# A change to a kernel

A Trainium2 kernel in raw Bass. Each change is traced through the code before it is run; then its result is given, and at the end why.

## The inputs

From the reference program:

~~~python
D_MODEL = 1024
BATCH = 1
SEQ = 512
DEPTH = 1
HEAD_DIM = 64
A_GROUPS = ((128, 1), (512, 4), (2048, 16))
A_HEADS = 4
B_Q_HEADS = 8
B_KV_HEADS = 2
B_GROUP = B_Q_HEADS // B_KV_HEADS
B_WINDOW = 128
C_HEADS = 4
X_HEADS = 4
MEM_LEN = 256
D_FF = -(-8 * D_MODEL // (3 * 256)) * 256
NUM_BUCKETS = 32
MAX_DISTANCE = 2048
BLOCK = 128
N_A_BIAS = len(A_GROUPS) * A_HEADS
N_BIAS_HEADS = N_A_BIAS + B_Q_HEADS
FGATE_BIAS = 3.0
NEG_INF = -1e30
LN_EPS = 1e-5
ALPHA = (2 * DEPTH) ** 0.25
BETA = (8 * DEPTH) ** -0.25
IN_SPLITS = (
    len(A_GROUPS) * A_HEADS * HEAD_DIM,
    len(A_GROUPS) * A_HEADS * HEAD_DIM,
    len(A_GROUPS) * A_HEADS * HEAD_DIM,
    B_Q_HEADS * HEAD_DIM,
    B_KV_HEADS * HEAD_DIM,
    B_KV_HEADS * HEAD_DIM,
    C_HEADS * HEAD_DIM,
    C_HEADS * HEAD_DIM,
    C_HEADS * HEAD_DIM,
    C_HEADS,
    3 * D_MODEL,
)
IN_WIDTH = sum(IN_SPLITS)
SPLIT_POINTS = [int(p) for p in np.cumsum(IN_SPLITS)[:-1]]
~~~

The reference program's inputs, by name, type and shape:

~~~text
x: float32 [1, 512, 1024]
mem: float32 [1, 256, 1024]
w_in: float32 [1, 1024, 6916]
b_in: float32 [1, 6916]
attn_sinks: float32 [1, 8]
w_branch_a: float32 [1, 256, 1024]
w_branch_b: float32 [1, 512, 1024]
w_branch_c: float32 [1, 256, 1024]
w_mix_out: float32 [1, 1024, 1024]
ln1_g: float32 [1, 1024]
ln1_b: float32 [1, 1024]
w_xq: float32 [1, 1024, 256]
w_xkv: float32 [1, 1024, 512]
w_xo: float32 [1, 256, 1024]
ln2_g: float32 [1, 1024]
ln2_b: float32 [1, 1024]
w_ffn_in: float32 [1, 1024, 5632]
w_ffn_out: float32 [1, 2816, 1024]
ln3_g: float32 [1, 1024]
ln3_b: float32 [1, 1024]
rel_bias: float32 [32, 20]
~~~

## The kernel

This version passes the check below. Parts that the changes do not touch are left out, as marked.

~~~python
from contextlib import ExitStack
import numpy as np
import concourse.bass as bass
from concourse import mybir
from concourse.alu_op_type import AluOpType as ALU
F32 = mybir.dt.float32
F32R = mybir.dt.float32r
BF16 = mybir.dt.bfloat16
ACT = mybir.ActivationFunctionType
P = 128
D = 1024
SEQ = 512
# ... lines 13 to 18 left out
D_FF = 2816
N_BIAS = N_G * N_AH + N_BH
N_BUCKETS, MAX_DIST = 32, 2048
ALPHA = 2.0 ** 0.25
LN_EPS = 1e-5
SCALE = DH ** -0.5
MASK = -1e30
HUGE = 3e38
QA, KA, VA0 = 0, 768, 1536
QB, KB, VB0 = 2304, 2816, 2944
QC, KC, VC0 = 3072, 3328, 3584
GATES = 3844
IN_W = GATES + 3 * D
VBC_N = 128 + 256 + 4
# ... lines 33 to 39 stand in the diff
PAD_LINE = 488
HOLD_SMALL = 320
N_TAB_A = 3 * (P // ROW_COPIES)
N_TAB_ALL = N_TAB_A + P // ROW_COPIES
def t5_bucket(dist):
    exact = N_BUCKETS // 2
    safe = np.maximum(dist, exact).astype(np.float32)
    large = exact + (np.log(safe / exact) / np.log(MAX_DIST / exact) * (N_BUCKETS - exact)).astype(np.int32)
    return np.where(dist < exact, dist, np.minimum(large, N_BUCKETS - 1)).astype(np.int32)
def table_constants():
    d1 = 2 * P - 1 - np.arange(SEG1)
    d4 = P - 1 - np.arange(SEG4)
    dist = np.concatenate([d1, 4 * d4, 4 * d4])
    bucket = t5_bucket(np.maximum(dist, 0))
# ... lines 54 to 65 left out
PV0 = 4
PQA = 6
PVBC = 18
# ... lines 69 to 78 left out
N_PAIR = D // 256
# ... lines 80 to 93 left out
def products_in_order():
    order = []
    for n in range(N_BLOCK):
        order.append(("P1", n))
        if n:
            order.append(("P4", n - 1))
        order.append(("P5", n))
        if n:
            order.append(("P3", n - 1))
        order += [("P6", n), ("P2", n), ("P7", n)]
    return order + [("P4", N_BLOCK - 1), ("P3", N_BLOCK - 1)]
PRODUCT = {key: m for m, key in enumerate(products_in_order())}
LAST = N_BLOCK - 1
N_FIRST = 8
N_DEEP = 4
T_FIRST = FF_T - N_TAIL
OUT_PRODUCTS = ["P1", "P5", "P6", "P2", "P7", "P3", "P4"]
BANK_ORDER = [0, 2, 4, 6, 5, 7, 1, 3]
# ... lines 112 to 118 stand in the diff
            order.append(("P4", n - 1))
        order.append(("P5", n))
# ... lines 121 to 127 stand in the diff
            order.append(("P1", n))
            if inner:
                order.append(("P4", n - 1))
            order.append(("P5", n))
            if inner:
                order.append(("P3", n - 1))
            order += [("P6", n), ("P2", n), ("P7", n)]
        n = 3 * i - 1
        order += [("K0", 2 * i), ("K4", 2 * i), ("P4", n), ("P3", n), ("K0", 2 * i + 1), ("K4", 2 * i + 1)]
    return order
GATE_OP = {key: m for m, key in enumerate(gate_products_in_order())}
N_GATE_OPS = len(GATE_OP)
N_GATE_BLOCK = 3 * (N_PAIR - 1)
GATE_HALVES = (N_HEAD_BLOCK // 2 + (N_GATE_BLOCK + 1) // 2, N_HEAD_BLOCK // 2 + N_GATE_BLOCK // 2)
# ... lines 142 to 172 left out
        for at, kind, b0, first in ((1, "A1", 896, True), (3, "A2", 1408, False)):
# ... lines 174 to 211 left out
def front_for_splitters():
    order, split = [], PVBC
    for i, (what, n) in enumerate(FRONT):
        nxt = n if what == "piece" else min(m for w, m in FRONT[i:] if w == "piece")
        if what != "back" and nxt + 1 > split:
            split = nxt + 1
            order.append(("split", split))
        order.append((what, n))
    return order
# ... lines 221 to 223 left out
        first = 2 * j - 7 if j < 8 else C_SCORES_AT[j - 8]
# ... lines 225 to 227 left out
def build_layer(nc, A, out):
    JOBS = make_jobs() + make_cross_jobs()
# ... lines 230 to 252 left out
    for n, (j, g) in enumerate(group_list):
        kind, h, first, last = JOBS[j][1][g][2:]
# ... lines 255 to 260 left out
        if last:
# ... lines 262 to 283 left out
    with ExitStack() as ctx:
# ... lines 285 to 472 left out
        seg_ps, seg_ready, seg_out, table_in = sem("seg_ps"), sem("seg_ready"), sem("seg_out"), sem("table_in")
# ... lines 474 to 516 left out
        g_hi, g_lo, g_prod = sem("g_hi"), sem("g_lo"), sem("g_prod")
# ... lines 518 to 591 left out
        def left_operand(kind, part):
# ... lines 593 to 595 left out
            if kind == "P2":
# ... lines 597 to 604 left out
        def right_operand(kind, n):
            if kind == "P1":
                return w_quarter(n, 0, 0)
            if kind == "P2":
# ... lines 609 to 646 left out
        def gate_left(kind, n, part):
# ... lines 648 to 650 left out
            if kind == "P2":
# ... lines 652 to 666 left out
        def gate_right(kind, n):
# ... lines 668 to 674 left out
            return gate_quarter(n, *{"P1": (0, 0), "P2": (1, 0), "P3": (1, 1), "P7": (0, 1)}[kind])
        def block_no(n):
            return n + N_HEAD_BLOCK
        def loads_before(n):
            return (n + N_HEAD_BLOCK) // 2 + 1
# ... lines 680 to 697 left out
        def h_left(kind, part):
# ... lines 699 to 702 left out
            if kind == "P2":
# ... lines 704 to 713 left out
        def out_right(kind, k):
            if kind in ("P5", "P6", "P4"):
                return out_t(0 if kind == "P5" else 1, k)
            row, col = {"P1": (0, 0), "P2": (1, 0), "P3": (1, 1), "P7": (0, 1)}[kind]
# ... lines 718 to 720 left out
        OUT_BANKS = {"P1": (0, 2), "P2": (0, 2), "P5": (5, 7), "P3": (1, 3), "P6": (4, 6), "P7": (4, 6), "P4": (4, 6)}
        def pieces_counted(p):
            return PVBC - PQA + 1 if p == PVBC else 1
# ... lines 724 to 745 left out
        def raw_piece(p):
# ... lines 747 to 751 left out
            if PVBC <= p < PQB:
# ... lines 753 to 758 left out
        def is_tile_piece(p):
            return PQA <= p < PVBC or PQB <= p < PM or PKX <= p < PVX or PF <= p < PO
# ... lines 761 to 768 left out
        def chunk_loads(c):
# ... lines 770 to 772 left out
            if p < PV0:
# ... lines 774 to 777 left out
            if p < PVBC:
# ... lines 779 to 806 left out
        for c in range(CO + FF_PAIR):
            if CO + N_FIRST // 2 <= c < CO + T_FIRST // 2:
                continue
            if PQA // 2 <= c < PVBC // 2:
# ... lines 811 to 817 left out
        def _(sp):
# ... lines 819 to 827 left out
            def load(c):
                if PVBC // 2 <= c < PVBC // 2 + 2:
                    sp.wait_ge(g_lo, GATE_OP["P3", c - PVBC // 2 - 2] + 1)
# ... lines 831 to 847 left out
            def tables(tab, rows, h0, nh, width, cols):
                for a in range(0, P, ROW_COPIES):
                    src = bass.AP(rows, h0 * ROW_COPIES * width + P - 1 - a,
                                  [[width - 1, ROW_COPIES], [ROW_COPIES * width, nh], [1, cols]])
                    sp.dma_start(tab[a:a + ROW_COPIES, h0:h0 + nh, :], src).then_inc(table_in, 16)
            def head_weights(c):
                n = c - PVBC // 2
                if n < 2 - N_HEAD_BLOCK:
                    sp.wait_ge(lo_done, last_piece(c - 2) + 1)
                else:
                    sp.wait_ge(g_lo, GATE_OP["P3", n - 2] + 1)
                k8 = raw[c % 2][:, :].rearrange("p (k c) -> p k c", k=KT)
                n0 = 256 * block_no(n)
                sp.dma_start(k8[:, 0:4, :], w_in[:, 0:4, n0:n0 + 256]).then_inc(gate_half[c % 2], 16)
                sp.dma_start(k8[:, 4:8, :], w_in[:, 4:8, n0:n0 + 256]).then_inc(gate_in[c % 2], 16)
            for c in range(2, CG):
                if PQA // 2 <= c < PVBC // 2:
                    head_weights(c)
                else:
                    load(c)
                if c == TAB_A_AFTER:
# ... lines 869 to 874 stand in the diff
                    tables(tab1, rows1, N_AH, N_BH, SEG1, 256)
                if c == 3:
                    sp.dma_start(memt_raw[:, :, :], A["memt"].rearrange("(k p) m -> p k m", p=P)).then_inc(mem_in, 16)
            for q in range(4):
                sp.wait_ge(lo_done, PG + 2 * q - 2)
                k8 = raw[q % 2][:, :].rearrange("p (k c) -> p k c", k=KT)
                if q < 3:
                    n0 = GATES + q * D
                    sp.dma_start(k8, w_in[:, :, n0:n0 + 256]).then_inc(raw_in[q % 2], 16)
                else:
                    for w, (k0, k1) in zip(w_br, ((0, 2), (2, 6), (6, 8))):
                        sp.dma_start(k8[:, k0:k1, :], w[:, :, 0:256]).then_inc(raw_in[1], 16)
            def branch_weights(i):
                if i > 1:
                    sp.wait_ge(g_lo, GATE_OP["K4", 2 * i - 1] + 1)
                for w, (k0, k1) in zip(w_br, ((0, 2), (2, 6), (6, 8))):
                    sp.dma_start(branch_w[:, k0:k1, :], w[:, :, i * 256:(i + 1) * 256]).then_inc(branch_in, 16)
            for i in range(1, N_PAIR):
                for n in range(3 * i - 3, 3 * i):
# ... lines 894 to 897 left out
                    else:
                        if n % 3 == 2:
                            branch_weights(i)
                        sp.wait_ge(g_lo, GATE_OP["P3", n - 2] + 1)
# ... lines 902 to 906 left out
            sp.wait_ge(g_lo, GATE_OP["P3", N_GATE_BLOCK - 2] + 1)
            load(CM + 1)
            sp.wait_ge(g_lo, GATE_OP["P3", N_GATE_BLOCK - 1] + 1)
            load(CM)
            sp.wait_ge(g_prod, GATE_OP["P6", N_GATE_BLOCK - 1] + 1)
# ... lines 912 to 972 left out
        def _(pool):
# ... lines 974 to 1009 left out
            def gate_weight_sums(n):
                pool.wait_ge(gate_half[raw_of(n)], 16 * loads_before(n))
                if n > -N_HEAD_BLOCK:
                    pool.wait_ge(g_t2_done, block_no(n))
                    pool.wait_ge(g_lo, GATE_OP["P5", n - 1] + 1)
                pool.tensor_tensor(g_t1[:, :, :], gate_quarter(n, 0, 1), gate_quarter(n, 0, 0), ALU.subtract).then_inc(g_t1_done, 1)
            pool.wait_ge(rel_ready, 3)
            gate_weight_sums(-N_HEAD_BLOCK)
# ... lines 1018 to 1023 left out
            for n in range(1 - N_HEAD_BLOCK, 0):
# ... lines 1025 to 1082 left out
        def _(act):
            def split(p):
                c = chunk_of(p)
                act.wait_ge(raw_in[c % 2], arrive_at[c])
                if p == PO:
                    act.wait_ge(prod_done, PRODUCT["P5", LAST] + 1)
                elif PO < p < PO + 3:
                    act.wait_ge(prod_done, PRODUCT["P7", LAST] + 1 if p == PO + 1 else len(PRODUCT))
                elif p == PO + T_FIRST:
                    act.wait_ge(out_prod, out_op("P6", N_DEEP))
                elif p == PO + T_FIRST + 1:
                    act.wait_ge(right_lo, out_op("P5", N_DEEP))
                elif p == PO + T_FIRST + 2:
                    act.wait_ge(piece_done, counted(PO + N_FIRST - 1) + 1)
                elif p == PO + T_FIRST + 3:
                    act.wait_ge(right_lo, out_op("P1", N_DEEP))
# ... lines 1099 to 1105 stand in the diff
                act.copy(hi, src).then_inc(hi_done, pieces_counted(p))
            def turn_drain(n, count):
                t, hf = n // 2, n % 2
                act.wait_ge(turned, count + 1 - KT)
                act.copy(xt_hi[:, 4 * hf:4 * hf + 4, t * P:(t + 1) * P],
                         ps[:, 2 * t + hf, :].rearrange("p (k c) -> p k c", k=4)).then_inc(turn_hi, 1)
            def first_split(k):
                act.wait_ge(first_in[k] if k < 3 else raw_in[0], 16)
                cols = slice(512 * (k % 2), 512 * (k % 2) + 512)
                act.copy(w_hi[1 - k // 2][:, cols], raw[0][:, 512 * k:512 * k + 512]).then_inc((first_hi, hi_done)[k % 2], 1)
            def x_split(k):
                act.wait_ge(x_in[k if k < 4 else k // 2 + 2], 16)
                act.copy(xt_hi[:, k, :], xt_raw[:, k, :]).then_inc(turn_hi, 1)
            def exps(j, b):
# ... lines 1120 to 1170 left out
            def gate_round(kind, n):
                m = GATE_OP[kind, n]
                if kind in ("K0", "K4"):
                    act.wait_ge(branch_in, 48 * (n // 2))
                elif kind == "P1":
                    act.wait_ge(gate_half[raw_of(n)], 16 * loads_before(n))
                elif kind in ("P2", "P3"):
                    act.wait_ge(gate_in[raw_of(n)], 16 * loads_before(n))
                else:
                    act.wait_ge({"P5": g_t1_done, "P6": g_t2_done, "P7": g_t3_done, "P4": g_t4_done}[kind], block_no(n) + 1)
                first = m - GATE_OP["P1", 0] if n >= 0 else m
                if first >= 4 or first < 0:
                    act.wait_ge(g_prod, m - 3)
                elif n < 0:
                    act.wait_ge(piece_done, PQA - 1 if first < 2 else PQA)
                else:
                    act.wait_ge(piece_done, PG + 7 if first < 2 else PG + 8)
                act.copy(gate_slot(n, m, 0), gate_right(kind, n)).then_inc(g_hi, 1)
            def gate_seed(n):
                act.wait_ge(g_prod, GATE_OP["P1", n] + 1)
                if n >= 0 and n % 3 == 0:
                    act.wait_ge(merged_even, n // 3 + 1)
                elif n == 1:
                    act.wait_ge(merged_odd, 1)
                act.copy(gate_c(n), gate_a(n)).then_inc(g_seed, 1)
            def gate_u2(n):
                act.wait_ge(g_prod, GATE_OP["P6", n] + 1)
                if 2 - N_HEAD_BLOCK <= n < 0:
                    act.wait_ge(proj_out, PQA + 2 * (block_no(n) - 1))
                act.copy(gate_held(n)[:, LO], gate_c(n)).then_inc(g_u2, 1)
            def gate_u3(n):
                act.wait_ge(g_prod, GATE_OP["P7", n] + 1)
                act.copy(gate_held(n)[:, HI], gate_c(n)).then_inc(g_u3, 1)
            def head_left(n):
                act.wait_ge(g_prod, GATE_OP["P2", n] + 1)
                head_out(n, LO, gate_a(n))
            def head_right(n):
                act.wait_ge(g_prod, GATE_OP["P4", n] + 1)
                head_out(n, HI, gate_c(n))
            def head_out(n, cols, src):
                p = 2 * block_no(n)
                dst = qk[:, p, cols]
                if p % 6 >= 2:
                    rows = slice(cols.start // 4, cols.stop // 4)
                    dst = qk[:, p, :].rearrange("p (s i) -> p s i", s=4)[:, :, rows]
                    src = src.rearrange("p (i s) -> p s i", s=4)
                if p < T_KA:
                    act.activation(dst, src, ACT.Identity, bias=bias_q[:, p:p + 1], scale=SCALE).then_inc(sig_left, 1)
                else:
                    act.activation(dst, src, ACT.Identity, bias=bias_t[:, p:p + 1]).then_inc(sig_left, 1)
# ... lines 1221 to 1228 stand in the diff
                        gate_round("P6", n)
                        head_right(n - 1)
                    gate_round("P2", n)
                    if first:
# ... lines 1233 to 1243 stand in the diff
                        if first:
# ... lines 1245 to 1261 stand in the diff
                        split(n)
                elif what == "scores":
                    for b in range(len(JOBS[n][0])):
                        exps(n, b)
                        if (n, b) == (N_AH - 1, 1):
                            split(AMID_SCORES)
                elif what == "piece":
                    if n == 22:
                        act.wait_ge(abs_ready, 1)
                        act.activation(fl[:, 1, :, :], fl[:, 0, :, :], ACT.Exp).then_inc(act_f, 1)
                        act.wait_ge(act_f, 1)
                        act.activation(fl[:, 2, :, :], fl[:, 1, :, :], ACT.Ln, bias=1.0).then_inc(act_f, 1)
                elif what == "turns":
# ... lines 1275 to 1308 left out
            def sigmoid_left(n):
                i, br = n // 3 + 1, n % 3
                act.wait_ge(g_prod, GATE_OP["P2", n] + 1)
                act.wait_ge(merged_even, i)
                sigmoid(sg[:, 2 * br, LO], gate_a(n), i, br, 0).then_inc(sig_left, 1)
            def sigmoid_right(n):
                i, br = n // 3 + 1, n % 3
                act.wait_ge(g_prod, GATE_OP["P4", n] + 1)
# ... lines 1317 to 1326 left out
            def gate_first(n):
                gate_round("P2", n)
                gate_seed(n)
                gate_round("P7", n)
                gate_u2(n)
                gate_round("P1", n + 1)
                gate_round("P4", n)
                sigmoid_left(n)
                gate_round("P5", n + 1)
                gate_u3(n)
                merged_round(2 * (n // 3) + 1)
            def gate_inner(n, last):
                i = n // 3 + 1
                gate_round("P3", n - 1)
                gate_seed(n)
                gate_round("P6", n)
                sigmoid_right(n - 1)
                gate_round("P2", n)
                gate_round("P7", n)
                gate_u2(n)
                if last:
                    gate_round("K0", 2 * i)
                    gate_round("K4", 2 * i)
                else:
                    gate_round("P1", n + 1)
                gate_round("P4", n)
                sigmoid_second(n - 1)
                sigmoid_left(n)
                if not last:
                    gate_round("P5", n + 1)
                    gate_u3(n)
            def gate_tail(i):
                n = 3 * i - 1
                gate_u3(n)
                gate_round("P3", n)
                gate_round("K0", 2 * i + 1)
                gate_round("K4", 2 * i + 1)
                sigmoid_right(n)
                if i < N_PAIR - 1:
                    gate_round("P1", n + 1)
                    gate_round("P5", n + 1)
                sigmoid_second(n)
                merged_round(2 * i)
                if i < N_PAIR - 1:
                    gate_round("P6", n + 1)
                else:
                    act.wait_ge(g_prod, GATE_OP["K0", 2 * i + 1] + 1)
# ... lines 1374 to 1387 left out
            gate_round("P1", 0)
            gate_round("P5", 0)
            merged_round(0)
            gate_round("P6", 0)
# ... lines 1392 to 1396 left out
            act.wait_ge(g_prod, N_GATE_OPS)
# ... lines 1398 to 1474 left out
            def op_round(kind, n):
# ... lines 1476 to 1480 left out
                elif kind in ("P2", "P3"):
# ... lines 1482 to 1504 left out
            def silu_left(n):
                act.wait_ge(prod_done, PRODUCT["P2", n] + 1)
# ... lines 1507 to 1525 left out
            def ffn_block(n):
# ... lines 1527 to 1538 left out
                op_round("P2", n)
# ... lines 1540 to 1585 left out
            def out_round(kind, k):
                m = out_op(kind, k)
                if kind in ("P1", "P2", "P3"):
                    act.wait_ge(wide_in[{"P1": (0, 0), "P2": (1, 0), "P3": (1, 1)}[kind]], 16 if kind == "P2" else 32)
# ... lines 1590 to 1624 left out
        def _(dve):
# ... lines 1626 to 1632 left out
            def rest_of(p):
                dve.wait_ge(hi_done, counted(p) + 1)
                src, hi, lo = raw_piece(p)
                dve.tensor_tensor(lo, src, f32(hi), ALU.subtract).then_inc(lo_done, pieces_counted(p))
# ... lines 1637 to 1658 left out
            def drain_piece(p):
                if p == PV0 + 1:
                    dve.wait_ge(piece_done, p + 1)
                    for b in range(2):
                        dve.tensor_tensor(va[:, 2 * b:2 * b + 2, 0:256], ps[:, b, :].rearrange("p (t c) -> p t c", t=2),
                                          bv[:, 0:256].unsqueeze(1).broadcast_to([P, 2, 256]), ALU.add).then_inc(proj_out, 1)
                elif p == PV12 + 3:
                    dve.wait_ge(piece_done, p + 1)
                    for t in range(TT):
                        dve.tensor_tensor(va[:, t, 256:768], ps[:, 2 + t, :], bv[:, 256:768], ALU.add).then_inc(proj_out, 1)
                elif p == PVBC + 3:
                    dve.wait_ge(piece_done, p + 1)
                    for t in (3, 0, 1, 2):
                        dve.tensor_tensor(vbc[:, t, :], ps[:, 4 + t, 0:VBC_N], bv[:, 768:768 + VBC_N], ALU.add).then_inc(proj_out, 1)
                    dve.wait_ge(proj_out, 18 + 4)
                    dve.scalar_tensor_tensor(out=fl[:, 0, :, :], in0=vbc[:, :, 384:388], scalar=-1.0,
                                             in1=vbc[:, :, 384:388], op0=ALU.mult, op1=ALU.min).then_inc(abs_ready, 1)
                elif PQB <= p < PG:
                    n = p - PQB
                    dve.wait_ge(piece_done, p + 1)
                    bank = 4 + (n + 3) % 4
                    if n == 4:
                        dve.wait_ge(score_ps, bank_index[(N_AH - 1, 3)] + 1)
                        for kv in range(2):
                            for hf in range(2):
                                ins = dve.tensor_scalar(qk[64 * hf:64 * hf + 64, T_KB + kv, :], ps[64 * kv:64 * kv + 64, bank, :],
                                                        bias_t[64 * kv:64 * kv + 64, 22:23], None, ALU.add)
                        ins.then_inc(proj_out, 1)
                    elif n < 7:
                        tile, col = (T_QB + n, 18 + n) if n < 4 else (T_QC + n - 5, 24 + n - 5)
                        dve.tensor_scalar(qk[:, tile, :], ps[:, bank, :], bias_t[:, col:col + 1], SCALE,
                                          ALU.add, ALU.mult).then_inc(proj_out, 1)
                    else:
                        dve.tensor_scalar(qk[:, T_KC + n - 7, :], ps[:, bank, :], bias_t[:, 26 + n - 7:27 + n - 7], None,
                                          ALU.add).then_inc(proj_out, 1)
# ... lines 1694 to 1770 left out
            rest_of(2)
            x_rest(6)
            x_rest(7)
            rest_of(3)
            def gate_op_rest(kind, n):
                m = GATE_OP[kind, n]
                dve.wait_ge(g_hi, m + 1)
                dve.tensor_tensor(gate_slot(n, m, 1), gate_right(kind, n), f32(gate_slot(n, m, 0)), ALU.subtract).then_inc(g_lo, 1)
            def gate_t23(n):
                dve.wait_ge(g_t1_done, block_no(n) + 1)
                dve.wait_ge(gate_in[raw_of(n)], 16 * loads_before(n))
                if n not in (0, -N_HEAD_BLOCK):
                    dve.wait_ge(g_lo, GATE_OP["P4", n - 1] + 1)
                dve.tensor_tensor(second_sum(n), gate_quarter(n, 1, 1), g_t1[:, :, :], ALU.subtract).then_inc(g_t2_done, 1)
                dve.tensor_tensor(gate_quarter(n, 0, 1), gate_quarter(n, 1, 1), gate_quarter(n, 0, 1),
                                  ALU.subtract).then_inc(g_t3_done, 1)
            def gate_t4(n):
                dve.wait_ge(g_lo, GATE_OP["P6", n] + 1)
# ... lines 1789 to 1794 stand in the diff
                dve.wait_ge(g_u2, block_no(n) + 1)
                dve.tensor_tensor(gate_held(n)[:, LO], gate_b(n), gate_held(n)[:, LO], ALU.add).then_inc(g_c12, 1)
            def head_second(n):
                p = 2 * block_no(n) + 1
                dve.wait_ge(g_c22, block_no(n) + 1)
                dve.wait_ge(g_c12, block_no(n) + 1)
                dve.wait_ge(sig_left, 2 * block_no(n) + 2)
                dst, src = qk[:, p, :], gate_held(n)
                if p % 6 >= 2:
                    dst = dst.rearrange("p (s i) -> p s i", s=4)
                    src = src.rearrange("p (i s) -> p s i", s=4)
                if p < T_KA:
                    dve.tensor_scalar(dst, src, bias_t[:, p:p + 1], SCALE, ALU.add, ALU.mult).then_inc(proj_out, 2)
                else:
                    dve.tensor_scalar(dst, src, bias_t[:, p:p + 1], None, ALU.add).then_inc(proj_out, 2)
            def head_blocks():
                gate_op_rest("P1", -N_HEAD_BLOCK)
# ... lines 1812 to 1819 stand in the diff
                        gate_t23(n)
                        gate_op_rest("P6", n)
                    gate_op_rest("P2", n)
                    gate_op_rest("P7", n)
# ... lines 1824 to 1833 stand in the diff
                    if n < 4 - N_HEAD_BLOCK:
                        dve.wait_ge(mem_hi, block_no(n) + 1)
# ... lines 1836 to 1843 stand in the diff
                dve.wait_ge(seg_ps, 2)
                dve.tensor_tensor(seg_row[:, 0:SEG_CUT], ps[0:N_BIAS, 7, 0:SEG_CUT], seg_mask[:, 0:SEG_CUT], ALU.add).then_inc(seg_ready, 1)
                dve.tensor_tensor(seg_row[:, SEG_CUT:SEG_N], ps[0:N_BIAS, 6, 0:SEG_N - SEG_CUT], seg_mask[:, SEG_CUT:SEG_N],
                                  ALU.add).then_inc(seg_ready, 1)
                link(dve.tensor_scalar(neg_sink[:, :], sink[:, :], -1.0, None, ALU.mult))
            dve.wait_ge(turn_lo, KT)
            dve.tensor_tensor(A_22, A_21, A_22, ALU.add).then_inc(gx_sum, 1)
            dve.wait_ge(gx_sum, 1)
            dve.tensor_tensor(A_21, A_11, A_21, ALU.subtract).then_inc(gx_sum, 1)
            dve.wait_ge(gx_sum, 2)
            dve.tensor_tensor(A_11, A_22, A_11, ALU.subtract).then_inc(gx_sum, 1)
            dve.wait_ge(gx_sum, 3)
            dve.tensor_tensor(A_12, A_12, A_11, ALU.subtract).then_inc(gx_sum, 1)
            dve.wait_ge(small_in, 16 * 6)
            dve.tensor_scalar(bias_q, bias_t[:, 0:6], SCALE, None, ALU.mult).then_inc(gx_whole, 1)
            rest_of(PV0)
            for j in (1, 2):
# ... lines 1861 to 1874 stand in the diff
                    rest_of(n)
                elif what == "scores":
                    scores_out(n)
                elif what == "turns":
                    pt_drain(n + 1)
                elif what == "piece":
                    drain_piece(n)
                    if n == 28:
                        dve.wait_ge(factor_ready, 2)
                        scale_probs(0)
                    if n == 23:
                        dve.wait_ge(act_f, 2)
                        dve.scalar_tensor_tensor(out=logf[:, :, :], in0=vbc[:, :, 384:388], scalar=0.0, in1=fl[:, 2, :, :],
                                                 op0=ALU.min, op1=ALU.subtract).then_inc(dve_step, 1)
# ... lines 1889 to 1942 left out
            dve.wait_ge(table_in, 16 * N_TAB_ALL)
            for i in range(N_GROUP_PAIRS):
                if i + 1 < N_GROUP_PAIRS:
                    pt_drain(2 * i + 3)
                if i == 0:
                    rest_of(PG + 1)
# ... lines 1949 to 1960 left out
            def merge_times(i, b, br):
                f = 2 * i + b
                if br == 0:
# ... lines 1964 to 1966 left out
                    else:
                        dve.wait_ge(g_prod, GATE_OP["K4", f] + 1)
# ... lines 1969 to 1991 left out
            def gate_first(n):
# ... lines 1993 to 1995 left out
                gate_op_rest("P2", n)
                gate_op_rest("P7", n)
                merge_times(i, 1, 2)
                gate_t4(n)
                gate_op_rest("P1", n + 1)
                gate_op_rest("P4", n)
                merge_add(i, 1, 1)
                merge_add(i, 1, 2)
                gate_op_rest("P5", n + 1)
                merge_rest(2 * i + 1)
            def gate_inner(n, last):
                i = n // 3 + 1
                gate_c22(n - 1)
                gate_op_rest("P3", n - 1)
                gate_t23(n)
                gate_op_rest("P6", n)
                gate_op_rest("P2", n)
                gate_op_rest("P7", n)
                gate_t4(n)
                gate_c12(n - 1)
                if last:
                    gate_op_rest("K0", 2 * i)
                    gate_op_rest("K4", 2 * i)
                else:
                    gate_op_rest("P1", n + 1)
                gate_op_rest("P4", n)
                if not last:
                    gate_op_rest("P5", n + 1)
            def gate_tail(i):
                n = 3 * i - 1
                last = i == N_PAIR - 1
                gate_c22(n)
                gate_op_rest("P3", n)
                gate_op_rest("K0", 2 * i + 1)
                merge_times(i, 0, 0)
                gate_op_rest("K4", 2 * i + 1)
                merge_times(i, 0, 1)
                if not last:
                    gate_op_rest("P1", n + 1)
                merge_times(i, 0, 2)
                gate_c12(n)
                merge_add(i, 0, 1)
                if not last:
                    gate_op_rest("P5", n + 1)
                merge_add(i, 0, 2)
                if last:
                    rest_of(PM)
                else:
                    gate_t23(n + 1)
                    gate_op_rest("P6", n + 1)
                merge_rest(2 * i)
            rest_of(PG + 2)
# ... lines 2048 to 2050 left out
            rest_of(PG + 3)
# ... lines 2052 to 2057 left out
            rest_of(PG + 4)
# ... lines 2059 to 2063 left out
            rest_of(PG + 5)
            gate_sum_rest(2, 3)
            rest_of(PG + 6)
            rest_of(PG + 7)
# ... lines 2068 to 2070 left out
            gate_op_rest("P1", 0)
            merge_times(0, 0, 2)
            merge_add(0, 0, 1)
            gate_op_rest("P5", 0)
            merge_add(0, 0, 2)
            gate_t23(0)
            merge_rest(0)
            gate_op_rest("P6", 0)
# ... lines 2079 to 2085 left out
            rest_of(PM + 1)
# ... lines 2087 to 2145 left out
            for p in range(PM + 2, PKX + 2):
                rest_of(p)
# ... lines 2148 to 2175 left out
            rest_of(PXQ)
            rest_of(PXQ + 1)
            turn_tile(1, 3)
            rest_of(PVX)
# ... lines 2180 to 2182 left out
            rest_of(PVX + 1)
            query_out(0, 1)
            rest_of(PXO)
            query_out(1, 0)
            rest_of(PXO + 1)
# ... lines 2188 to 2200 left out
            rest_of(PF)
# ... lines 2202 to 2205 left out
            rest_of(PF + 1)
# ... lines 2207 to 2218 left out
            rest_of(PF + 2)
# ... lines 2220 to 2223 left out
            rest_of(PF + 3)
# ... lines 2225 to 2279 left out
            def times_left(j):
                dve.wait_ge(prod_done, PRODUCT["P2", 2 * j + 1] + 1)
# ... lines 2282 to 2297 left out
            def ffn_block(n):
# ... lines 2299 to 2308 left out
                op_rest("P2", n)
# ... lines 2310 to 2315 left out
                if n == LAST:
                    rest_of(PO)
# ... lines 2318 to 2355 left out
            rest_of(PO + 1)
# ... lines 2357 to 2364 left out
                dve.tensor_tensor(h_left(kind, 1), h_sums[:, {"P5": 3, "P7": 2, "P6": 0, "P3": 1}[kind], :, :],
                                  f32(h_left(kind, 0)), ALU.subtract).then_inc(h_sum_lo, 1)
# ... lines 2367 to 2388 left out
            rest_of(PO + 2)
# ... lines 2390 to 2394 left out
            rest_of(PO + 3)
            dve.wait_ge(h_sum, 2)
            dve.tensor_tensor(H_A, H_D, H_A, ALU.subtract).then_inc(h_sum, 1)
            h_add(H_B, "P2")
# ... lines 2399 to 2403 left out
            rest_of(PO + 4)
            h_rest("P6")
            h_rest("P3")
            rest_of(PO + 5)
# ... lines 2408 to 2413 left out
            rest_of(PO + 6)
# ... lines 2415 to 2420 left out
            rest_of(PO + 7)
# ... lines 2422 to 2438 left out
            for half, t in enumerate((out_ta, out_tb)):
                out_rest("P2", half)
# ... lines 2441 to 2445 left out
            for half, t in enumerate((out_ta, out_tb)):
                out_rest("P2", 2 + half)
# ... lines 2448 to 2453 left out
            for k in range(N_DEEP):
                out_rest("P7", k)
                if k < 2:
                    rest_of(PO + T_FIRST + k)
            out_rest("P3", 0)
            rest_of(PO + T_FIRST + 2)
# ... lines 2460 to 2464 left out
            rest_of(PO + T_FIRST + 3)
# ... lines 2466 to 2468 left out
            rest_of(PO + FF_T - 2)
            rest_of(PO + FF_T - 1)
# ... lines 2471 to 2480 left out
        def _(pe):
# ... lines 2482 to 2498 left out
            def v_piece(p, k0, nk, cols, place, pick, x_hi=xt_hi, x_lo=xt_lo, tiles=TT):
                s = p % 2 if p >= PQA else (p + 1) % 2
                wh, wl = (w[s][:, 0:nk * cols].rearrange("p (k c) -> p k c", k=nk) for w in (w_hi, w_lo))
                for kk in range(nk):
                    k = k0 + kk
                    for t in range(tiles):
                        bank, c0, first, last = place(t)
# ... lines 2506 to 2542 left out
            for p in range(PV0, PQA):
                pe.wait_ge(lo_done, p + 1)
                v_piece_two(pe, p, w_hi[::-1], w_lo[::-1], xt_hi, xt_lo, ps, 4 * (p - PV0), range(TT), lambda t: (t // 2, 256 * (t % 2)),
                            mm3, natural).then_inc(piece_done, 1)
            def gate_product(kind, n):
                m = GATE_OP[kind, n]
                pe.wait_ge(g_lo, m + 1)
                if n == 0 and kind in ("P5", "P6", "P3"):
                    pe.wait_ge(gx_lo, 4 + {"P5": 1, "P6": 3, "P3": 4}[kind])
                elif n == -N_HEAD_BLOCK and kind in ("P5", "P6", "P7", "P3"):
                    pe.wait_ge(gx_lo, {"P5": 1, "P6": 2, "P7": 3, "P3": 4}[kind])
                if kind == "P1":
                    if n == -N_HEAD_BLOCK:
                        pe.wait_ge(proj_out, 4)
                        pe.wait_ge(seg_ready, 2)
                    elif n == 1 - N_HEAD_BLOCK:
                        pe.wait_ge(proj_out, PQA)
                    elif n == 0:
                        pe.wait_ge(sig_done, 6)
                    elif n == 1:
                        pe.wait_ge(merged_even, 1)
                    else:
                        pe.wait_ge(sig_left, 2 * block_no(n) - 3)
                    if n > 0 and n % 3 == 0:
                        pe.wait_ge(merged_even, n // 3 + 1)
                    if n > 1 and n % 3 == 1:
                        pe.wait_ge(merged_odd, n // 3 + 1)
                elif kind == "P5":
                    if n > 1 or 1 - N_HEAD_BLOCK < n < 0:
                        pe.wait_ge(g_c12, block_no(n) - 1)
                elif kind == "P6":
                    pe.wait_ge(g_seed, block_no(n) + 1)
                elif kind == "P7":
                    pe.wait_ge(g_u2, block_no(n) + 1)
                elif kind == "P4":
                    pe.wait_ge(g_u3, block_no(n) + 1)
                elif kind == "P3":
                    pe.wait_ge(g_c22, block_no(n) + 1)
                w_h, w_l = gate_slot(n, m, 0), gate_slot(n, m, 1)
                x_h, x_l = gate_left(kind, n, 0), gate_left(kind, n, 1)
                dst = (gate_a if kind in ("P1", "P2") else gate_b if kind in ("P5", "P3") else gate_c)(n)
                clear = kind in ("P1", "P5")
                for k in range(4):
                    pe.matmul(dst, w_h[:, k, :], x_h[:, k, :], start=clear and k == 0, stop=False, skip_group_check=True)
# ... lines 2587 to 2593 stand in the diff
                gate_product("P5", n)
                if n > -N_HEAD_BLOCK:
                    gate_product("P3", n - 1)
# ... lines 2597 to 2602 stand in the diff
                rows = slice(t * P, (t + 1) * P)
                band = slice(max(t - 1, 0) * P, (t + 1) * P)
                half_ = slice(64 * (h % 2), 64 * (h % 2) + 64)
                if kind == "X":
                    return qx[half_, h // 2, rows], kx[half_, h // 2, :]
                if kind == "A0":
                    return qk[half_, T_QA + h // 2, rows], qk[half_, T_KA + h // 2, band]
                if kind in ("A1", "A2"):
                    g = int(kind[1])
                    return qk[half_, T_QA + 2 * g + h // 2, rows], qk[half_, T_KA + 2 * g + h // 2, rows]
                if kind == "B":
                    return qk[half_, T_QB + h // 2, rows], qk[half_, T_KB + h // 4, band]
                return qk[half_, T_QC + h // 2, rows], qk[half_, T_KC + h // 2, 0:(t + 1) * P]
            def key_gates(h, n):
# ... lines 2617 to 2678 left out
            def times_v(n):
                work = []
                for i in (n, n + 1):
                    j, g = group_list[i]
                    _, products, kind, h, first, last = JOBS[j][1][g]
# ... lines 2684 to 2689 left out
                    work.append([(ps[acc_half(kind, h), acc_bank(m), q0:q0 + cols], v_tile(kind, h, kb),
                                  turned_probs(i)[:, c0:c0 + cols], first and x == 0, last and x == len(products) - 1)
# ... lines 2692 to 2701 left out
            for what, n in FRONT:
# ... lines 2703 to 2706 left out
                elif what == "piece":
                    p = n
                    if n == PVBC:
                        pe.wait_ge(sig_left, 2 * N_HEAD_BLOCK - 1)
                        pe.wait_ge(g_c12, N_HEAD_BLOCK - 1)
                    pe.wait_ge(lo_done, p + 1)
                    if p < PQB:
                        v_piece(p, 2 * (p - PVBC), 2, VBC_N, lambda t: (4 + t, 0, 0, 0), natural)
# ... lines 2715 to 2803 left out
            def branch_half(kind, f):
                i, b = f // 2, f % 2
                m = GATE_OP[kind, f]
# ... lines 2807 to 2821 left out
                ins.then_inc(g_prod, 1)
            for i in range(1, N_PAIR):
                for n in range(3 * i - 3, 3 * i):
                    gate_product("P1", n)
                    if n % 3:
                        gate_product("P4", n - 1)
                    gate_product("P5", n)
                    if n % 3:
                        gate_product("P3", n - 1)
                    gate_product("P6", n)
                    gate_product("P2", n)
                    gate_product("P7", n)
                branch_half("K0", 2 * i)
                branch_half("K4", 2 * i)
                gate_product("P4", 3 * i - 1)
                gate_product("P3", 3 * i - 1)
# ... lines 2838 to 3005 left out
            def product(kind, n):
# ... lines 3007 to 3027 left out
                dst = (bank_a if kind in ("P1", "P2") else bank_b if kind in ("P5", "P3") else bank_c)(n)
# ... lines 3029 to 3044 left out
            for n in range(N_BLOCK):
# ... lines 3046 to 3052 left out
                product("P2", n)
# ... lines 3054 to 3147 left out
~~~

## The check

Each version is built for the chip and then run in the instruction-level simulator with its race detector on. The run must end, and the outputs must be finite and agree with the reference within bounds. A version can fail by a data race, a semaphore race, a deadlock, NaN or inf, wrong values, a read of memory that it has not written, or a refusal by the build. The simulator fills memory that was never written with NaN and refuses most reads of bytes that still belong to an earlier tile. The race detector takes semaphore waits and drains, with what follows from them, as order. Queue order serves between TensorE's matmuls and transposes, except in the row-tile case below; on another engine it does not order a compute instruction's write after an earlier compute instruction's read, whatever the distance. It also counts as data races, when nothing orders them, two engines on one PSUM bank and 32-partition quadrant, reads included; two matmuls from different row tiles of one tiling mode into one bank and quadrant; and two Pool instructions in which different Q7 cores both read or both write the same 16 partitions, the cores being counted from each operand's start partition. A wait on an engine's compute instruction covers its earlier compute instructions. Most reads of SBUF or PSUM bytes last written under another tensor's name are refused, padding included.

## Change 1, to the kernel above

~~~diff
--- before.py
+++ after.py
@@ -33,7 +33,7 @@
 SEG1, SEG4, SEG16 = 3 * P - 1, 2 * P - 1, 2 * P - 1
 SEG_N = SEG1 + SEG4 + SEG16
 PT_SLOTS = 4
-TAB_A_AFTER, TAB_B_AFTER = 7, 9
+TAB_A_AFTER, TAB_B_AFTER = 8, 10
 SEG_CUT = 448
 ROW_COPIES = 16
 LINE_PAD = 112
@@ -112,7 +112,7 @@
 N_HEAD_BLOCK = (PVBC - PQA) // 2
 def gate_products_in_order():
     order = []
-    for n in range(-N_HEAD_BLOCK, 0):
+    for n in range(-N_HEAD_BLOCK, -1):
         inner = n > -N_HEAD_BLOCK
         order.append(("P1", n))
         if inner:
@@ -121,7 +121,7 @@
         if inner:
             order.append(("P3", n - 1))
         order += [("P6", n), ("P2", n), ("P7", n)]
-    order += [("P4", -1), ("P3", -1)]
+    order += [("P1", -1), ("P4", -2), ("P6", -1), ("P3", -2), ("P7", -1), ("P5", -1), ("P2", -1), ("P4", -1), ("P3", -1)]
     for i in range(1, N_PAIR):
         for n in range(3 * i - 3, 3 * i):
             inner = n > 3 * i - 3
@@ -869,6 +869,7 @@
                     sp.wait_ge(seg_out, 16 * 4)
                     sp.wait_ge(mem_lo, 4)
                     tables(tab1, rows1, 0, N_AH, SEG1, 256)
+                if c == TAB_A_AFTER + 1:
                     tables(tab4, rows4, 0, N_AH, SEG4, P)
                     tables(tab16, rows16, 0, N_AH, SEG16, P)
                 if c == TAB_B_AFTER:
@@ -1099,7 +1100,7 @@
                 elif p > PO + T_FIRST + 3:
                     act.wait_ge(out_prod, out_op("P4", 2 * (p - PO - T_FIRST - 3)))
                 elif PVBC <= p < PVBC + 2:
-                    act.wait_ge(g_prod, GATE_OP["P7" if p == PVBC else "P3", -1] + 1)
+                    act.wait_ge(g_prod, GATE_OP["P2" if p == PVBC else "P3", -1] + 1)
                 elif p >= 2:
                     act.wait_ge(piece_done, counted(slot_spent(p)) if p < PO else counted(slot_spent(p) + 2) - 2)
                 src, hi, _ = raw_piece(p)
@@ -1221,8 +1222,8 @@
             def head_blocks():
                 for kind in ("P1", "P5", "P6"):
                     gate_round(kind, -N_HEAD_BLOCK)
-                for n in range(-N_HEAD_BLOCK, 0):
-                    first, last = n == -N_HEAD_BLOCK, n == -1
+                for n in range(-N_HEAD_BLOCK, -1):
+                    first = n == -N_HEAD_BLOCK
                     if not first:
                         gate_round("P3", n - 1)
                         gate_seed(n)
@@ -1233,11 +1234,10 @@
                         gate_seed(n)
                     gate_round("P7", n)
                     gate_u2(n)
-                    if not last:
-                        gate_round("P1", n + 1)
+                    gate_round("P1", n + 1)
                     gate_round("P4", n)
                     head_left(n)
-                    if not last:
+                    if n < -2:
                         gate_round("P5", n + 1)
                     gate_u3(n)
                     if n < 4 - N_HEAD_BLOCK:
@@ -1245,17 +1245,28 @@
                             act.wait_ge(mem_in, 16)
                         ks = slice(2 * block_no(n), 2 * block_no(n) + 2)
                         act.copy(memt_hi[:, ks, :], memt_raw[:, ks, :]).then_inc(mem_hi, 1)
+                gate_seed(-1)
+                gate_round("P6", -1)
+                gate_round("P3", -2)
+                head_right(-2)
+                gate_round("P7", -1)
+                gate_u2(-1)
+                gate_round("P5", -1)
+                gate_round("P2", -1)
+                gate_round("P4", -1)
+                gate_u3(-1)
                 gate_round("P3", -1)
+                split(PVBC)
+                head_left(-1)
                 head_right(-1)
             act.wait_ge(table_src, 16 * 6)
             act.copy(one_hot_b[:, 0:SEG_N], one_hot[:, :]).then_inc(one_hot_ready, 1)
+            split(PV0)
             for j in (1, 2, 3, 4):
                 act.wait_ge(gx_sum, 4)
                 act.copy(head_sum(j, 0), HEAD_SUMS[j - 1]).then_inc(gx_hi, 1)
-            split(PV0)
             split(PV0 + 1)
             head_blocks()
-            split(PVBC)
             for what, n in front_for_splitters():
                 if what == "split":
                     if n != AMID_SCORES:
@@ -1789,6 +1800,8 @@
                 dve.tensor_tensor(second_sum(n), gate_quarter(n, 1, 0), second_sum(n), ALU.subtract).then_inc(g_t4_done, 1)
             def gate_c22(n):
                 dve.wait_ge(g_u3, block_no(n) + 1)
+                if n == -1:
+                    dve.wait_ge(g_prod, GATE_OP["P5", n] + 1)
                 dve.tensor_tensor(gate_held(n)[:, HI], gate_b(n), gate_held(n)[:, HI], ALU.add).then_inc(g_c22, 1)
             def gate_c12(n):
                 dve.wait_ge(g_prod, GATE_OP["P3", n] + 1)
@@ -1812,8 +1825,9 @@
                 gate_op_rest("P5", -N_HEAD_BLOCK)
                 gate_t23(-N_HEAD_BLOCK)
                 gate_op_rest("P6", -N_HEAD_BLOCK)
-                for n in range(-N_HEAD_BLOCK, 0):
-                    first, last = n == -N_HEAD_BLOCK, n == -1
+                drain_piece(PV0 + 1)
+                for n in range(-N_HEAD_BLOCK, -1):
+                    first = n == -N_HEAD_BLOCK
                     if not first:
                         gate_c22(n - 1)
                         gate_op_rest("P3", n - 1)
@@ -1824,10 +1838,9 @@
                     gate_t4(n)
                     if not first:
                         gate_c12(n - 1)
-                    if not last:
-                        gate_op_rest("P1", n + 1)
+                    gate_op_rest("P1", n + 1)
                     gate_op_rest("P4", n)
-                    if not last:
+                    if n < -2:
                         gate_op_rest("P5", n + 1)
                     if not first:
                         head_second(n - 1)
@@ -1836,8 +1849,20 @@
                         ks = slice(2 * block_no(n), 2 * block_no(n) + 2)
                         dve.tensor_tensor(memt_lo[:, ks, :], memt_raw[:, ks, :], f32(memt_hi[:, ks, :]),
                                           ALU.subtract).then_inc(mem_lo, 1)
+                gate_t23(-1)
+                gate_op_rest("P6", -1)
+                gate_c22(-2)
+                gate_op_rest("P3", -2)
+                gate_op_rest("P7", -1)
+                gate_t4(-1)
+                gate_op_rest("P5", -1)
+                gate_op_rest("P2", -1)
+                gate_c12(-2)
+                gate_op_rest("P4", -1)
+                head_second(-2)
+                gate_op_rest("P3", -1)
                 gate_c22(-1)
-                gate_op_rest("P3", -1)
+                rest_of(PVBC)
                 gate_c12(-1)
                 head_second(-1)
             def small_tables():
@@ -1861,14 +1886,12 @@
                 dve.wait_ge(gx_hi, j)
                 dve.tensor_tensor(head_sum(j, 1), HEAD_SUMS[j - 1], f32(head_sum(j, 0)), ALU.subtract).then_inc(gx_lo, 1)
             drain_piece(PV12 + 3)
+            rest_of(PV0 + 1)
             small_tables()
-            rest_of(PV0 + 1)
             for j in (3, 4):
                 dve.wait_ge(gx_hi, j)
                 dve.tensor_tensor(head_sum(j, 1), HEAD_SUMS[j - 1], f32(head_sum(j, 0)), ALU.subtract).then_inc(gx_lo, 1)
-            drain_piece(PV0 + 1)
             head_blocks()
-            rest_of(PVBC)
             dve.wait_ge(table_in, 16 * N_TAB_A)
             for what, n in front_for_splitters():
                 if what == "split":
@@ -2587,7 +2610,7 @@
                     pe.matmul(dst, w_l[:, k, :], x_h[:, k, :], start=False, stop=False, skip_group_check=True)
                     ins = pe.matmul(dst, w_h[:, k, :], x_l[:, k, :], start=False, stop=k == 3, skip_group_check=True)
                 ins.then_inc(g_prod, 1)
-            for n in range(-N_HEAD_BLOCK, 0):
+            for n in range(-N_HEAD_BLOCK, -1):
                 gate_product("P1", n)
                 if n > -N_HEAD_BLOCK:
                     gate_product("P4", n - 1)
@@ -2597,6 +2620,13 @@
                 gate_product("P6", n)
                 gate_product("P2", n)
                 gate_product("P7", n)
+            gate_product("P1", -1)
+            gate_product("P4", -2)
+            gate_product("P6", -1)
+            gate_product("P3", -2)
+            gate_product("P7", -1)
+            gate_product("P5", -1)
+            gate_product("P2", -1)
             gate_product("P4", -1)
             gate_product("P3", -1)
             def operands(kind, h, t):
~~~

### Trace

Step 1, hunks in order.
- TAB_A_AFTER, TAB_B_AFTER go from 7, 9 to 8, 10: table DMAs, `table_in`.
- `gate_products_in_order`: block -1 gets its own order, renumbering GATE_OP.
- SP: tab4 and tab16 move behind chunk 9.
- `split(PVBC)` waits on P2 of block -1 instead of P7.
- ACT `head_blocks`: loop stops at -2, with a written-out tail. `split(PV0)` goes before the head-sum copies, `split(PVBC)` before `head_left(-1)`.
- DVE `gate_c22`: extra `g_prod` wait at n == -1.
- DVE `head_blocks`: `drain_piece(PV0 + 1)` moves inside, plus a tail with `rest_of(PVBC)`.
- DVE start: `rest_of(PV0 + 1)` goes before `small_tables`.
- PE: loop to -2 and a written-out tail.

Step 2, numbering. N_HEAD_BLOCK = (18-6)/2 = 6. Block -6 takes m 0-4; blocks -5 to -2 take seven each, so block -2 holds P1 26, P4(-3) 27, P5 28, P3(-3) 29, P6 30, P2 31, P7 32. The tail is P1(-1) 33, P4(-2) 34, P6 35, P3(-2) 36, P7 37, P5 38, P2 39, P4 40, P3 41. The old order also ended at 41, so ops of n >= 0 keep their numbers.

Step 3. Do the three engines issue in that order? ACT at n=-2: P1(-1), P4(-2), no P5 since `n < -2` is false; then P6, P3(-2), P7, P5, P2, P4, P3. DVE rests: P1(-1), P4(-2), P6, P3(-2), P7, P5, P2, P4, P3. PE is the same. At n=-3 the P5(-2) round is still issued. Counts `g_hi`, `g_lo`, `g_prod` match m+1 everywhere.

Step 4, deadlock walk of the tail on ACT.
- `gate_seed(-1)` needs g_prod 34; PE P1(-1) needs g_lo 34 and sig_left 2*5-3 = 7, which is head_left(-3).
- P6 (35) needs g_prod 32 and g_t2_done 6; DVE `gate_t23(-1)` needs g_lo 35, its own earlier work, and g_t1_done 6 from Pool, which needs g_lo 29.
- P3(-2) needs g_prod 33; head_right(-2) needs 35, PE P4(-2) needing g_u3 5, already issued.
- u2(-1) needs g_prod 36 and proj_out 6+2*4 = 14, which is head_second(-3), before the tail on DVE.
- P4(-1) (40) needs g_prod 37: PE P3(-2) needs g_c22 5, from `gate_c22(-2)`, placed before its rest.
- u3(-1) needs 38: PE P7 needs g_u2 6, issued.
No cycle up to P3(-1).

Step 5, the end. ACT `split(PVBC)` needs g_prod 40, through P2(-1), and chunk 9. SP issues `load(9)` at g_lo 37. DVE puts the P3(-1) rest and `gate_c22(-1)` before `rest_of(PVBC)`, so PE P3(-1) is not blocked by it. `gate_c12(-1)` then needs 42. Chunk 10 waits for g_lo 42, reached earlier on DVE. It runs through.

Step 6. Does `gate_c22(-1)` read P5 too early? u3 now covers only P7 (37), while P5 is 38. The added `dve.wait_ge(g_prod, GATE_OP["P5", n] + 1)` waits for 39. PE P3(-1), which accumulates into gate_b, still waits for g_c22 6. For -2, P5 (28) precedes P7 (32), so u3 suffices.

Step 7, the other sums. P6(-1) waits for g_seed 6, so P2(-1) cannot touch gate_a before the seed is read. P7 waits for u2 and P4 for u3. P5(-1) clears gate_b(-1) after g_c12 >= 4, i.e. c12(-3). P3(-2) in gate_b(-2) now precedes P5(-1); the old order held both sums open together, so their banks differ. Head_right(-2) beside P6(-1) touches gate_c of two blocks, which the old seed-before-head_right order shows to be different.

Step 8. Can seed(-1) overwrite what head_right(-3) reads, both on ACT, where queue order is no cover? u2(-2) follows head_right(-3) on ACT; PE P7(-2) waits for g_u2; P1(-1) follows on PE; seed(-1) waits for P1(-1). Ordered.

Step 9, weight operands. Slots are reused at distance four: `g_prod, m - 3` holds. g_t1(0) on Pool waits for the P5(-1) rest. second_sum is rewritten after g_lo 35. t3 overwrites quarter (0,1) after g_t1_done; P5 reads g_t1 only. `split(PVBC)` still waits for the number 40: ops 38 and 39 finished as before, only their names changed. `load(9)` takes block -2's raw buffer after P3(-2), its last reader; P4(-2) and t4(-2) are earlier.

Step 10, the moved drain. It reads banks 0 and 1, and block -6 may now run before it. P1(-6) explicitly waits for proj_out 4 (banks 2-5 drained) and seg_ready 2 (banks 6, 7); P1(-5) waits for proj_out 6. The bank functions are left out. The PVBC pieces write banks 4-7 after sig_left 11 and g_c12 5, which frees all of block -2 and gate_a(-1) but not b or c of -1. That fits even blocks living in 4-7 and odd b and c in 0-3. So block -6 most likely misses banks 0 and 1, while block -5 is held by proj_out 6. Order of proj_out increments stays 4, 2, then head_second.

Step 11, start-up. `rest_of(PV0 + 1)` needs ACT's split, behind gx copies needing gx_sum 4, all earlier on DVE. It needs nothing of `small_tables`. PE's piece_done 6 needs lo_done 6, now earlier, so the drain can complete. P6(-6) on ACT needs piece_done 6; satisfied.

Step 12, tables. Can `table_in` 16*24 be met by B's increments? B follows chunk 10 with no SP wait on table_in; before it followed chunk 9 in the same manner, also ahead of the DVE wait. tab4 and tab16 go out after g_lo reaches 37 and B after 42, five products later. The wait counts are unchanged, though no printed semaphore separates A from B in either version; some risk remains. The destinations are disjoint head ranges.

Step 13, front. PE's PVBC piece needs sig_left 11: head_right(-2) is 10, head_left(-1) is 11. `front_for_splitters` begins at PVBC+1, so no piece is split twice.

Step 14, weighing. No fault is found. The riskiest new access is block -6's PSUM writes beside the delayed drain of banks 0 and 1, closed by `pe.wait_ge(proj_out, PQA)` at block -5 if block -6 stays in banks 4-7. P5's late place is closed by the new g_prod wait. The version is expected to pass.

Verdict before the run: it passes the check (chance of passing: 82 in 100).

### Result

The version failed with a semaphore race.

~~~text
SemaphoreRace: DVE (I-2851) waits for semaphore $131 table_in >= 384, which can be met by SP (I-109) (incremented it to 144), SP (I-110) (incremented it to 160), SP (I-111) (incremented it to 176), SP (I-112) (incremented it to 192), SP (I-113) (incremented it to 208), SP (I-114) (incremented it to 224), SP (I-115) (incremented it to 240), SP (I-116) (incremented it to 256), SP (I-117) (incremented it to 272), SP (I-118) (incremented it to 288), SP (I-119) (incremented it to 304), SP (I-120) (incremented it to 320), SP (I-121) (incremented it to 336), SP (I-122) (incremented it to 352), SP (I-123) (incremented it to 368), SP (I-124) (incremented it to 384) and also by SP (I-114) (incremented it to 224), SP (I-115) (incremented it to 240), SP (I-116) (incremented it to 256), SP (I-117) (incremented it to 272), SP (I-118) (incremented it to 288), SP (I-119) (incremented it to 304), SP (I-1
~~~

## Trying a fix

The DVE wait `table_in >= 384` is `16 * N_TAB_A`, with N_TAB_A = 24. SP I-109 to I-124, reaching 144 to 384, are the sixteen `tab4` and `tab16` loads. The second list is cut; it omits I-109 to I-113, so later table B increments likely replace them. Formerly all A tables preceded chunk 8's weights. P5(-1) needed that chunk, and its rest preceded P3(-2)'s, which released `load(9)` and B: likely the order that covered A. The line `if c == TAB_A_AFTER + 1:` puts `tab4` and `tab16` behind `load(9)`. Only `load(10)` follows before B, and nothing awaits it first; g_lo 42 needs no DMA issued after them. It is enough that B follow all A increments. An SP wait directly before B supplies this and keeps the new placement.

~~~diff
--- before.py
+++ after.py
@@ -874,4 +874,5 @@
                     tables(tab16, rows16, 0, N_AH, SEG16, P)
                 if c == TAB_B_AFTER:
+                    sp.wait_ge(table_in, 16 * N_TAB_A)
                     tables(tab1, rows1, N_AH, N_BH, SEG1, 256)
                 if c == 3:
~~~

All 24 table A loads are issued before the new wait, so 384 is reachable without B, and B's eight increments come after those 384. The DVE wait is then met by A alone, and the final count of 512 stays. SP waits only for its own earlier DMAs, so no cycle arises. The remaining risk is a second fault that this one hid, such as the moved drain of banks 0 and 1 beside block -6, whose bank functions are left out. Chance of passing: 88 in 100.

The patched version passed the check.

The run confirms that SP's wait orders B's increments behind all 24 A loads; the patched version was not run on a chip. The patch cures the fault and keeps change 1. It gives up the overlap of A still in flight with B, and holds SP's loads after chunk 10 behind A. That B's increments replace the missing ones in the cut list, and that the old chain covered A, were marked as likely. The run bears out the first, since the added wait orders only B and SP's later work behind A; the second is read from the printed order of the old code, not tested by the run.

## Why change 1 failed

The deciding rule is the check's: an increment that a wait did not count, and that could help meet it in place of one that it counted, is safe only if it is ordered after the wait or after the increments that the wait counted. Before the change, `load(9)` waited on P3(-2), which stood behind products that needed chunk 8, itself issued after A; that chain protected the count.

The Trainium skill's DMA page says that DMAs in flight sharing a semaphore can fill each other's count, with stale reads seen on trn2. A chip could thus start on unfinished A tables.

The trace in hindsight. Step 12 asked the right question and closed it wrongly. It says that B before "followed chunk 9 in the same manner" and that "no printed semaphore separates A from B in either version". An indirect order did exist. `head_weights` loads chunk 8 after A, `gate_round("P1", n)` waits for `gate_half` of that chunk, and in the old order P1(-1) stands before P3(-2), whose `g_lo` count gates `load(9)`. The step looked only for a direct wait on `table_in` and then took unchanged wait counts and a gap of five products as comfort; neither is an order.

The same walk on the new code shows the loss: both `split(PVBC)` and `rest_of(PVBC)` come after the P3(-1) round, so `g_lo` 42 proves nothing even about chunk 9. Step 14's "No fault is found" dropped the risk that step 12 had left open, and named the PSUM drain as riskiest; the patched version passed with that drain unchanged. Disjoint destinations do not help a shared counter.

To carry over. When DMA batches sharing one semaphore are moved among other loads, check that the second batch is issued after the wait that counts the first, or after some wait that depends on the whole first batch or, where the batch's loads and the later one each run on all 16 SDMA engines, on a same-queue load issued after it, following the chain through other engines. On a chip, rely on such a later load only as far as the DMA page's completion rules allow.
